# A change to a kernel

A Trainium2 kernel in Tile. Each change is traced through the code before it is run; then its result is given, and at the end why.

## The inputs

From the reference program:

~~~python
D_MODEL = 2048
BATCH = 1
SEQ = 512
DEPTH = 1
DEC_BATCH = 8
DEC_SEQ = 4
PAST_LEN = 2048
PAGE_SIZE = 128
N_META = 16
WINDOW = 128
BLOCK = 128
A_HEADS = 16
A_KV_HEADS = 4
A_GROUP = A_HEADS // A_KV_HEADS
A_HEAD_DIM = 64
A_ROT_DIM = A_HEAD_DIM // 4
A_ROPE_THETA = 500000.0
A_WIDTH = A_HEADS * A_HEAD_DIM
A_KV_WIDTH = A_KV_HEADS * A_HEAD_DIM
R_HEADS = 8
R_KEY_DIM = 128
R_VAL_DIM = 256
R_QK_WIDTH = R_HEADS * R_KEY_DIM
R_V_WIDTH = R_HEADS * R_VAL_DIM
R_ROPE_THETA = 10000.0
R_CHUNK = 128
EPS = 1e-6
GN_EPS = 1e-5
NEG_INF = -1e30
SPLITS = (A_WIDTH, A_KV_WIDTH, A_KV_WIDTH, A_WIDTH, R_QK_WIDTH, R_QK_WIDTH, R_V_WIDTH, R_V_WIDTH, D_MODEL, D_MODEL)
SPLIT_POINTS = tuple(int(s) for s in np.cumsum(SPLITS)[:-1])
IN_WIDTH = sum(SPLITS)
kernel_name = "hybrid_swa_sink_retention_meta_step"
_first_inputs = setup_inputs
_narrow_inputs = setup_inputs
~~~

The reference program's inputs, by name, type and shape:

~~~text
x_prompt: float32 [1, 512, 2048]
x_sample: float32 [8, 4, 2048]
cache_win_k: float32 [1, 8, 128, 4, 64]
cache_win_v: float32 [1, 8, 128, 4, 64]
state_ret: float32 [1, 8, 8, 128, 256]
meta_tokens: float32 [16, 2048]
norm_gain: float32 [1, 2048]
w_in: float32 [1, 2048, 12800]
q_norm_gain: float32 [1, 64]
k_norm_gain: float32 [1, 64]
attn_sinks: float32 [1, 16]
ret_gn_gain: float32 [1, 2048]
ret_gn_bias: float32 [1, 2048]
w_branch_attn: float32 [1, 1024, 2048]
w_branch_ret: float32 [1, 2048, 2048]
w_out: float32 [1, 2048, 2048]
~~~

## The kernel

This version passes the check below. Parts that the changes do not touch are left out, as marked.

~~~python
from contextlib import ExitStack
import numpy as np
import concourse.bass as bass
import concourse.tile as tile
from concourse import mybir
from concourse._compat import with_exitstack
F32 = mybir.dt.float32
F32R = mybir.dt.float32r
AF = mybir.ActivationFunctionType
ALU = mybir.AluOpType
AX = mybir.AxisListType
P = 128
D = 2048
NK = 16
SEQ = 512
NS = 32
NM = 16
TF = 560
TC = 544
NEG = -1e30
RH = 8
LG = np.log(1.0 - np.exp(np.linspace(np.log(1.0 / 32), np.log(1.0 / 512), RH))).astype(np.float32)
C_QA, C_KA, C_VA, C_ZA = 0, 1024, 1280, 1536
C_QR, C_KR, C_VR, C_ZR, C_GA, C_GR = 2560, 3584, 4608, 6656, 8704, 10752
def rope_angles(pos, rot, theta):
    half = rot // 2
    arg = np.float32(-np.log(theta) * 2.0) * np.arange(half, dtype=np.float32) / np.float32(rot)
    inv = np.exp(arg.astype(np.float64))
    ang = pos.astype(np.float32)[:, None] * inv.astype(np.float32)[None, :]
    a = ang.astype(np.float64)
    return np.cos(a).astype(np.float32), np.sin(a).astype(np.float32)
def shape_tables():
    f = np.float32
    t = {}
    t["c_ident"] = np.eye(P, dtype=f)
    pos = np.concatenate([16 + np.arange(SEQ), 2048 + np.tile(np.arange(4), 8), np.arange(NM)])
    pad = np.zeros(5 * P, np.int64)
    pad[:TF] = pos
    c, s = rope_angles(pad, 16, 500000.0)
    cc = np.concatenate([c, c], 1).reshape(5, P, 16).transpose(1, 0, 2)
    ss = np.concatenate([-s, s], 1).reshape(5, P, 16).transpose(1, 0, 2)
    t["c_arope"] = np.ascontiguousarray(np.stack([cc, ss], 1)).reshape(P, 160)
    c, s = rope_angles(pos, 128, 10000.0)
    t["c_rcos"] = np.ascontiguousarray(np.concatenate([c, c], 1).T)
    t["c_rsin"] = np.ascontiguousarray(np.concatenate([s, -s], 1).T)
    q = np.arange(P)[:, None]
    j = np.arange(P)[None, :]
    t["c_mask"] = np.concatenate(
        [np.where(j > q, 0, NEG), np.zeros((P, NM)), np.where(j <= q, 0, NEG), np.zeros((P, NM))],
        1).astype(f)
    sm = np.full((8, P, 176), NEG, f)
    for b in range(8):
        for g in range(4):
            for r in range(32):
                row = 32 * g + r
                tt = r % 4
                if r >= 16:
                    sm[b, row] = 0
                    continue
                sm[b, row, :128] = np.where(np.arange(128) > tt, 0, NEG)
                sm[b, row, 128 + 4 * b:128 + 4 * b + tt + 1] = 0
                sm[b, row, 160:176] = 0
    t["c_smask"] = sm
    sel = np.zeros((16, P), f)
    for g in range(4):
        for r in range(16):
            sel[4 * g + r // 4, 32 * g + r] = 1
    t["c_sel"] = sel
    lg = LG.astype(np.float64)
    ks = 128.0 ** -0.5
    rel = np.arange(P)[None, :] - np.arange(P)[:, None]
    dec = np.where(rel[None] >= 0, np.exp(np.maximum(rel, 0)[None] * lg[:, None, None]), 0.0) * ks
    qd = np.exp((np.arange(P)[None, :] + 1.0) * lg[:, None])
    t["c_dec"] = dec.astype(f)
    t["c_qdec"] = qd.astype(f)
    sd = np.zeros((RH, P, P), np.float64)
    for b in range(8):
        for t1 in range(4):
            for t2 in range(t1 + 1):
                col = 32 * (b % 4) + 4 * (b // 4) + t1
                for r in range(3):
                    sd[:, 32 * r + 4 * b + t2, col] = np.exp((t1 - t2) * lg) * ks
    t["c_sdec"] = sd.astype(f)
    wk = np.zeros((P, 2, RH), np.float64)
    wk[:, 0] = np.exp((127.0 - np.arange(P))[:, None] * lg[None]) * ks
    wk[:96, 1] = np.exp((3.0 - np.arange(96) % 4)[:, None] * lg[None]) * ks
    wk[96:112, 1] = np.exp((15.0 - np.arange(16))[:, None] * lg[None]) * ks
    mb = ((np.arange(P)[:, None] % 32) // 4 == np.arange(8)[None, :]) & (np.arange(P) < 96)[:, None]
    t["c_small"] = np.concatenate([wk.reshape(P, 16), mb], 1).astype(f)
    return t
TABLES = shape_tables()
@with_exitstack
def hybrid_step(ctx: ExitStack, tc: tile.TileContext, A, O):
    nc = tc.nc
    NSLOT = 50
    NLATE = 27
    NRAW = 6
    NSPL = 6
    W_AHEAD = 3
    NACT = 4
    LAG = 2
    D2, D3, D4, DQ = 2, 4, 3, 5
    ctx.enter_context(tc.manual_schedule())
    const = ctx.enter_context(tc.tile_pool(name="const", bufs=1))
    slotp = ctx.enter_context(tc.tile_pool(name="slotp", bufs=NSLOT))
    spl = ctx.enter_context(tc.tile_pool(name="spl", bufs=NSPL))
    k4 = ctx.enter_context(tc.tile_pool(name="k4", bufs=NRAW))
    sm = ctx.enter_context(tc.tile_pool(name="sm", bufs=3))
    dram = ctx.enter_context(tc.tile_pool(name="dram", bufs=1, space=bass.MemoryType.DRAM))
    st_setup, st_att, st_ret = ExitStack(), ExitStack(), ExitStack()
    pmain = ctx.enter_context(tc.tile_pool(name="pmain", bufs=2, space=bass.MemoryType.PSUM))
    psetup = st_setup.enter_context(tc.tile_pool(name="psetup", bufs=4, space=bass.MemoryType.PSUM))
    att = st_att.enter_context(tc.tile_pool(name="att", bufs=1))
    pools = {}
    def slot(dt=F32, name="slot"):
        return slotp.tile([P, TF], dt, tag="slot", name=name)
    def t4(dt=F32, name="t4"):
        return k4.tile([P, 1024], dt, tag="k4", name=name)
    def psb(name="psb"):
        return pools["side"].tile([P, 512], F32, tag="ps", name=name)
    def psmain(name="pm"):
        return pmain.tile([P, 2, 512], F32, tag="pm", name=name)
    def cst(shape, name, src=None, dt=F32):
        t = const.tile(shape, dt, name=name)
        if src is not None:
            nc.sync.dma_start(t, src)
        return t
    def tr(out, in_, n=P):
        nc.tensor.transpose(out, in_, ident[:n, :n])
    def split(hi, lo, src, eng=nc.vector):
        nc.scalar.activation(out=hi, in_=src, func=AF.Copy)
        eng.tensor_tensor(out=lo, in0=src, in1=hi.bitcast(F32), op=ALU.subtract)
    def r3(ap, n):
        return ap.rearrange("p (a n) -> p a n", n=n)
    a_scr = dram.tile([8, P, TC], F32, name="a_scr")
    m_scr = dram.tile([NK, P, TC], F32, name="m_scr")
    g_scr = dram.tile([NK, P, TC], F32, name="g_scr")
    r_scr = dram.tile([NK, P, TC], F32, name="r_scr")
    s_scr = dram.tile([NK, P, TC], F32, name="s_scr")
    nhalf = cst([P, 16], "nhalf")
    nc.gpsimd.memset(nhalf, -0.5)
    ss = cst([P, 5, 4], "xss")
    nc.gpsimd.memset(ss, 0.0)
    xparts = [[] for _ in range(5)]
    xp = A["x_prompt"][0].rearrange("(i p) d -> i p d", p=P)
    def load_x(i, cs=range(4)):
        for c in cs:
            t = slot(name="xin")
            nc.sync.dma_start(t[:, :512], xp[i][:, c * 512:c * 512 + 512])
            xparts[i].append(t[:, :512])
    ident = const.tile([P, P], F32, name="ident")
    gains_r = const.tile([48, P], F32, name="gains_r")
    def load_ext():
        xparts[4] = []
        for c in range(2):
            t = t4(name="xext")
            cs = slice(c * 1024, c * 1024 + 1024)
            nc.sync.dma_start(t[0:NS], A["x_sample"].rearrange("b t d -> (b t) d")[:, cs])
            nc.sync.dma_start(t[NS:48], A["meta_tokens"][:, cs])
            xparts[4] += [t[:48, :512], t[:48, 512:1024]]
    def rsqrt(out, in_, scale, eps, n):
        p = in_.shape[0]
        nc.vector.tensor_scalar(out=out, in0=in_, scalar1=scale, scalar2=eps, op0=ALU.mult, op1=ALU.add)
        nc.gpsimd.tensor_tensor(out=out, in0=out, in1=nhalf[:p, :n], op=ALU.pow)
    gains = cst([P, 48], "gains")
    xrs = cst([P, 5], "xrs")
    def sq(i, c):
        n = P if i < 4 else 48
        junk = att.tile([P, 512], F32, name="xjunk", bufs=2)
        x = xparts[i][c]
        if c % 2 == 0:
            nc.scalar.activation(out=junk[:n, :512], in_=x, func=AF.Square, accum_out=ss[:n, i, c:c + 1])
        else:
            nc.vector.scalar_tensor_tensor(out=junk[:n, :512], in0=x, scalar=1.0, in1=x, op0=ALU.mult,
                                           op1=ALU.mult, accum_out=ss[:n, i, c:c + 1])
    def norm(i):
        n = P if i < 4 else 48
        r = xrs[:, i:i + 1]
        nc.vector.tensor_reduce(out=r, in_=ss[:, i], axis=AX.X, op=ALU.add)
        rsqrt(r, r, 1.0 / D, 1e-6, 1)
        for c in range(4):
            x = xparts[i][c]
            if c == 3:
                nc.scalar.activation(out=x, in_=x, func=AF.Copy, scale=r[:n])
            else:
                nc.vector.tensor_scalar(out=x, in0=x, scalar1=r[:n], scalar2=None, op0=ALU.mult)
    XH, XL = [], []
    def make_x(k, half):
        if half == 0:
            XH.append(slot(F32R, "xh"))
            XL.append(slot(F32R, "xl"))
        px = psetup.tile([P, 512], F32, tag="px", name="px")
        c0, c1 = (0, 256) if half == 0 else (256, TF)
        for i in ((0, 1) if half == 0 else (2, 3, 4)):
            n = P if i < 4 else 48
            o = i * P - c0
            tr(px[:, o:o + n], xparts[i][k // 4][:, (k % 4) * P:(k % 4) * P + P], n)
        h, l = XH[k][:, c0:c1], XL[k][:, c0:c1]
        g = gains[:, k:k + 1]
        nc.scalar.activation(out=h, in_=px[:, :c1 - c0], func=AF.Copy, scale=g)
        nc.vector.scalar_tensor_tensor(out=l, in0=px[:, :c1 - c0], scalar=g, in1=h.bitcast(F32),
                                       op0=ALU.mult, op1=ALU.subtract)
    def start(j0, j1):
        load_x(0)
        nc.sync.dma_start(ident, A["c_ident"])
        for i, nm in enumerate(("norm_gain", "ret_gn_gain", "ret_gn_bias")):
            nc.sync.dma_start(gains_r[16 * i:16 * i + 16], A[nm].rearrange("o (k p) -> (o k) p", p=P))
        load_x(1)
        run_load(j0, 0)
        run_load(j0, 1)
        run_load(j1, 0)
        load_x(2)
        load_ext()
        load_x(3)
        run_load(j1, 1)
        for t, src in late_loads:
            nc.sync.dma_start(t, src)
        pg = psetup.tile([P, 512], F32, tag="px", name="pg")
        tr(pg[:, :48], gains_r, 48)
        nc.vector.tensor_copy(gains, pg[:, :48])
        for i in range(2):
            for c in range(4):
                sq(i, c)
            norm(i)
        for j in (j0, j1):
            j.cuts = ((0, 256), (256, TF))
        for k in range(3):
            make_x(k, 0)
        run_split(j0, 0)
        plan = {2: "20 21", 4: "22 23", 6: "n2", 9: "40 41", 10: "42 43", 11: "n4", 14: "30 31", 15: "32 33"}
        for k in range(NK):
            if k + 3 < NK:
                make_x(k + 3, 0)
            if k >= LAG:
                run_mm(j0, k - LAG, (0,))
            for o in plan.get(k, "").split():
                if o[0] == "n":
                    norm(int(o[1]))
                else:
                    sq(int(o[0]), int(o[1]))
            if k in (1, 5, 8):
                run_split(j0, {1: 1, 5: 2, 8: 3}[k], nc.gpsimd)
            if k in (9, 11):
                run_split(j1, {9: 0, 11: 1}[k], nc.gpsimd)
        norm(3)
        for k in range(NK - LAG, NK):
            run_mm(j0, k, (0,))
        for k in range(3):
            make_x(k, 1)
        j1.ahead = 8
        for k in range(j1.ahead):
            run_mm(j1, k, (0,))
        for k in range(NK):
            run_mm(j0, k, (1,))
            if k + 3 < NK:
                make_x(k + 3, 1)
            if k in (8, 13):
                run_split(j1, {8: 2, 13: 3}[k], nc.gpsimd)
        st_setup.close()
        pools["side"] = ctx.enter_context(tc.tile_pool(name="pside", bufs=4, space=bass.MemoryType.PSUM))
        j0.evac(None)
    late_loads = []
    def lcst(shape, name, src, pool=const):
        t = pool.tile(shape, F32, name=name)
        late_loads.append((t, src))
        return t
    mask = lcst([P, 288], "mask", A["c_mask"], pool=att)
    arope = lcst([P, 2, 5, 1, 16], "arope", A["c_arope"].rearrange("p (s a o d) -> p s a o d", s=2, a=5, o=1), pool=att)
    small = lcst([P, 24], "small", A["c_small"])
    qkg = att.tile([P, 2, 1, 64], F32, name="qkg")
    late_loads.append((qkg[:, 0], A["q_norm_gain"].unsqueeze(0).to_broadcast([P, 1, 64])))
    late_loads.append((qkg[:, 1], A["k_norm_gain"].unsqueeze(0).to_broadcast([P, 1, 64])))
    sinkb = lcst([P, 16], "sinkb", A["attn_sinks"].to_broadcast([P, 16]))
    sinkr = att.tile([P, 1], F32, name="sinkr")
    sel = lcst([16, P], "sel", A["c_sel"], pool=att)
    sinkc = lcst([16, 1], "sinkc", A["attn_sinks"].rearrange("o h -> h o"), pool=att)
    class Job:
        def __init__(self, w, c0, nk, rhs, n, evac, pre=None, need=None, kdone=None):
            self.w, self.c0, self.nk, self.rhs, self.n, self.evac = w, c0, nk, rhs, n, evac
            self.pre, self.need, self.kdone, self.cuts, self.ahead = pre, need, kdone, None, 0
            self.banked, self.tile = False, None
            self.ps, self.raw = None, None
            self.nsteps = nk // 4
    class Pair:
        STEPS = ((1, 0, True), (6, 1, True), (5, 2, True), (7, 1, False), (2, 0, False), (4, 1, False), (3, 2, False))
        nsteps = 7
        bank = 0
        def __init__(self, w, c0, nk, rhs, n, evac, pre=None, need=None, func=AF.Copy):
            self.w, self.c0, self.nk, self.rhs, self.n, self.evac = w, c0, nk, rhs, n, evac
            self.pre, self.need, self.func = pre, need, func
            self.raw, self.wsp = {}, {}
            self.y, self.got = None, 0
    pair_banks = []
    borrowed = [3]
    def pair_load(job, q):
        f, k = ((0, 0), (1, 0), (1, 1), (0, 1))[q]
        kh = job.nk // 2
        t = t4(name="wraw")
        wv = job.w[k * kh * P:(k + 1) * kh * P, job.c0 + f * P:job.c0 + f * P + P].rearrange("(k p) c -> p k c", p=P)
        nc.sync.dma_start(r3(t[:, :kh * P], P), wv)
        job.raw[q] = t[:, :kh * P]
        job.got += 1
    def wsum(out, a, b):
        nc.vector.tensor_tensor(out=out, in0=a, in1=b, op=ALU.add)
    def pair_sum(job, s):
        n = job.nk // 2 * P
        r = job.raw
        if s == 0:
            r["x"] = t4(name="wsum")[:, :n]
            wsum(r["x"], r[0], r[1])
        elif s == 1:
            wsum(r[0], r["x"], r[2])
        elif s == 2:
            wsum(r[1], r[1], r[2])
        elif s == 3:
            wsum(r[0], r[0], r[3])
    def pair_split(job, s):
        n = job.nk // 2 * P
        r = job.raw
        if s == 0:
            pair_sum(job, 0)
        src = r[0] if s < 2 else r.pop({2: 1, 3: "x", 4: 3, 5: 2, 6: 0}[s])
        hi, lo = (spl.tile([P, 1024], F32R, tag="spl", name="wspl")[:, :n] for _ in range(2))
        split(hi, lo, src)
        job.wsp[s] = r3(hi, P), r3(lo, P)
        pair_sum(job, s + 1)
    def pair_step(job, s):
        if s == 0:
            if not pair_banks:
                pair_banks.extend(psb(f"pp{i}") for i in range(4))
            c = Pair.bank
            Pair.bank += 3
            job.ps = [pair_banks[(c + i) % 4][:, :job.n] for i in range(3)]
            job.y = job.pre()
        n = job.n
        form, bank, fresh = Pair.STEPS[s]
        wh, wl = job.wsp.pop(s)
        kh = job.nk // 2
        seq = [(wh, k, q) for k in range(kh) for q in range(2)] + [(wl, k, 0) for k in range(kh)]
        for i, (w, k, q) in enumerate(seq):
            nc.tensor.matmul(job.ps[bank], w[:, k], job.rhs(form, k)[q], start=fresh and i == 0,
                             stop=i == len(seq) - 1, skip_group_check=True)
            if i % 6 == 5:
                clock[0] += 1
                side_step()
        a, b, d = job.ps
        (y0a, y0b), (y1a, y1b) = ((y[:, :n], y[:, n:2 * n]) for y in job.y)
        if s == 0:
            nc.scalar.activation(out=y1a, in_=a, func=AF.Copy)
        elif s == 1:
            nc.vector.tensor_tensor(out=y0b, in0=b, in1=y1a, op=ALU.add)
        elif s == 3:
            nc.vector.tensor_tensor(out=y1b, in0=b, in1=y1a, op=ALU.add)
            nc.vector.scalar_tensor_tensor(out=y1b, in0=d, scalar=-1.0, in1=y1b, op0=ALU.mult, op1=ALU.subtract)
        elif s == 4:
            nc.scalar.activation(out=y0a, in_=a, func=job.func)
        elif s == 5:
            nc.vector.scalar_tensor_tensor(out=y1a, in0=b, scalar=-1.0, in1=y1a, op0=ALU.mult, op1=ALU.subtract)
        elif s == 6:
            nc.vector.tensor_tensor(out=y0b, in0=d, in1=y0b, op=ALU.add)
        job.evac(s)
    def run_load(job, hf):
        if isinstance(job, Pair):
            return pair_load(job, hf)
        if hf == 0:
            job.raw, job.wsp = job.raw or {}, {}
        raw = t4(name="wraw")
        wv = job.w[hf * 8 * P:(hf + 1) * 8 * P, job.c0:job.c0 + P].rearrange("(k p) c -> p k c", p=P)
        nc.sync.dma_start(r3(raw, P), wv)
        job.raw[hf] = raw
    def run_split(job, s, eng=nc.vector):
        if isinstance(job, Pair):
            return pair_split(job, s)
        if s == 0 and job.pre:
            job.pre()
        src = r3(job.raw[s // 2], P)[:, 4 * (s % 2):4 * (s % 2) + 4]
        wt = spl.tile([P, 2, 4, P], F32R, tag="spl", name="wspl")
        hi, lo = wt[:, 0], wt[:, 1]
        split(hi, lo, src, eng)
        job.wsp[s] = hi, lo
        if s % 2 == 1:
            job.raw.pop(s // 2)
    def run_mm(job, k, hs=(0, 1)):
        if k == 0 and not job.ps:
            if job.banked:
                job.ps = [pair_banks[(Pair.bank + h) % 4] for h in range(2)]
                Pair.bank += 2
            else:
                t = job.tile = psmain("pproj")
                job.ps = [t[:, h] for h in range(2)]
        ps = job.ps
        cuts = job.cuts or ((0, job.n), (job.n, 2 * job.n))
        wh, wl = (w[:, k % 4] for w in job.wsp[k // 4])
        xh, xl = job.rhs(k)
        st, en = k == 0, k == job.nk - 1
        for w, x, a, e in ((wh, xh, st, False), (wh, xl, False, False), (wl, xh, False, en)):
            for h in hs:
                c0, c1 = cuts[h]
                nc.tensor.matmul(ps[h][:, :c1 - c0], w, x[:, c0:c1], start=a, stop=e)
    waiting, active = [], []
    clock = [0]
    def side_add(gen, delay=2):
        waiting.append([gen, clock[0] + delay])
    def side_step(nact=NACT, force=False):
        while waiting and len(active) < nact:
            active.append(waiting.pop(0))
        best = None
        for e in list(active):
            if e[1] <= clock[0] or force:
                if best is None or e[1] < best[1]:
                    best = e
                if not force:
                    break
        if best is None:
            return bool(active)
        try:
            d = next(best[0])
            best[1] = clock[0] + (d or 2)
        except StopIteration:
            active.remove(best)
        return True
    def side_drain(cond=lambda: False):
        while not cond() and (active or waiting):
            side_step(force=True)
    def run_jobs(jobs):
        steps = [(j, s) for j in jobs for s in range(j.nsteps)]
        loads = [(j, h) for j in jobs for h in range(4 if isinstance(j, Pair) else j.nsteps // 2)]
        start(jobs[0], jobs[1])
        loaded, done_ = 4, 8
        def held(job, s):
            return 2 if isinstance(job, Pair) else 1
        def lacking(job, s):
            return isinstance(job, Pair) and job.got < (3 if s < 2 else 4)
        def load_more():
            nonlocal loaded
            while loaded < len(loads):
                job = loads[loaded][0]
                live = sum(len(j.raw) for j in seen if j.raw)
                if isinstance(job, Pair):
                    spare = any(isinstance(j, Pair) and j.raw and not j.begun for j in seen + [job])
                    if live + spare >= NRAW - borrowed[0]:
                        return
                elif live >= 3:
                    return
                if job not in seen:
                    job.begun = False
                    job.raw = {}
                    seen.append(job)
                run_load(*loads[loaded])
                loaded += 1
        seen = [jobs[0], jobs[1]]
        for i, (j, s) in enumerate(steps):
            if i < 4:
                continue
            while done_ <= min(i + W_AHEAD, len(steps) - 1):
                if sum(held(*steps[q]) for q in range(i, done_ + 1)) > NSPL:
                    break
                load_more()
                if lacking(*steps[done_]):
                    if done_ > i:
                        break
                    side_drain(lambda: done.get("late"))
                    load_more()
                run_split(*steps[done_])
                steps[done_][0].begun = True
                done_ += 1
                load_more()
            seen[:] = [q for q in seen if q.raw or not getattr(q, "begun", True)]
            if isinstance(j, Pair):
                if s == 0 and j.need:
                    side_drain(j.need)
                pair_step(j, s)
                continue
            if s == 0 and j.need:
                side_drain(j.need)
            for k in range(4 * s, 4 * s + 4):
                run_mm(j, k, (1,) if k < j.ahead else (0, 1))
                if j.kdone:
                    j.kdone(k)
                if k == j.nk - 1:
                    j.evac(j.ps if j.banked else j.tile[:, :, :j.n])
                clock[0] += 1
                side_step()
                if k % 2:
                    side_step()
    def xr(k):
        return XH[k], XL[k]
    def evac_copy(ps, dst, n):
        nc.scalar.activation(out=r3(dst[:, :2 * n], n), in_=ps, func=AF.Copy)
    KH, KL = [None] * 4, [None] * 4
    done = {}
    rt = {}
    kxT = att.tile([P, 2, 48], F32, name="kxT")
    V4 = att.tile([P, 1024], F32, name="v4a")
    V4v = r3(V4, 256)
    vx = att.tile([48, 256], F32, name="vx")
    vz = att.tile([P, 4, 2, 64], F32, name="vz")
    nc.gpsimd.memset(vz, 0.0)
    vms = att.tile([P, 4, P], F32R, name="vms")
    qz = att.tile([P, 1024], F32, name="qz")
    qzv = qz.rearrange("p (b g c) -> p b g c", b=8, g=4)
    nc.gpsimd.memset(qz, 0.0)
    szs = att.tile([P, 8, 32], F32, name="szs")
    def to_tokens(raw, next_):
        kt = att.tile([P, 5, P], F32, tag="kt", name="kt", bufs=2)
        pa, pb = psb("pta"), psb("ptb")
        for i in range(4):
            tr(pa[:, i * P:i * P + P], raw[:, i * P:i * P + P])
        w = next_
        tr(pb[:w, :P], raw[:, SEQ:SEQ + w])
        nc.gpsimd.memset(kt[:, 4], 1.0)
        nc.scalar.activation(out=kt[:, 0:4], in_=r3(pa, P), func=AF.Copy)
        nc.vector.tensor_copy(kt[:w, 4], pb[:w, :P])
        return kt
    def norm_rope(kt, which):
        kv = kt.rearrange("p a (h d) -> p (a h) d", d=64)
        k4d = kt.rearrange("p a (h d) -> p a h d", d=64)
        sq = att.tile([P, 10, 64], F32, tag="sq", name="sq", bufs=1)
        nc.scalar.activation(out=sq, in_=kv, func=AF.Square)
        rs = sm.tile([P, 10, 1], F32, name="rs")
        rs2 = rs.rearrange("p a o -> p (a o)")
        nc.vector.tensor_reduce(out=rs2, in_=sq, axis=AX.X, op=ALU.add)
        rsqrt(rs2, rs2, 1.0 / 64, 1e-6, 10)
        yield 6
        nc.vector.tensor_tensor(out=kv, in0=kv, in1=rs.to_broadcast([P, 10, 64]), op=ALU.mult)
        nc.vector.tensor_tensor(out=kv, in0=kv, in1=qkg[:, which].to_broadcast([P, 10, 64]), op=ALU.mult)
        t1 = att.tile([P, 5, 2, 16], F32, name="rt1")
        t2 = att.tile([P, 5, 2, 16], F32, name="rt2")
        cc = arope[:, 0].to_broadcast([P, 5, 2, 16])
        nc.vector.tensor_tensor(out=t1, in0=k4d[:, :, :, 0:16], in1=cc, op=ALU.mult)
        for a, b in ((0, 8), (8, 0)):
            s = arope[:, 1, :, :, a:a + 8].to_broadcast([P, 5, 2, 8])
            nc.vector.tensor_tensor(out=t2[:, :, :, a:a + 8], in0=k4d[:, :, :, b:b + 8], in1=s, op=ALU.mult)
        nc.vector.tensor_tensor(out=k4d[:, :, :, 0:16], in0=t1, in1=t2, op=ALU.add)
    def k_side(n, raw):
        kt = to_tokens(raw, 48)
        yield 3
        yield from norm_rope(kt, 1)
        yield 6
        pk, pe = [psb("pk"), psb("pk2")], psb("pke")
        for i in range(4):
            o = pk[i // 2]
            c = 144 * (i % 2)
            tr(o[:, c:c + P], kt[:, i])
            if i < 3:
                nc.tensor.transpose(o[:, c + P:c + 144], kt[NS:48, 4], ident[NS:48, NS:48])
        tr(pe[:, :48], kt[:48, 4], 48)
        nc.vector.tensor_copy(kxT[:, n], pe[:, :48])
        for j in range(2):
            kh, kl = (att.tile([P, TF], F32R, tag="kk", name=q, bufs=8) for q in ("kh", "kl"))
            src = slice(64 * j, 64 * j + 64)
            for d in (slice(0, 64), slice(64, 128)):
                for c, w in ((0, 288), (288, 272)):
                    nc.scalar.activation(out=kh[d, c:c + w], in_=pk[c // 288][src, :w], func=AF.Copy)
            for d in (slice(0, 64), slice(64, 128)):
                for c, w in ((0, 288), (288, 272)):
                    nc.vector.tensor_tensor(out=kl[d, c:c + w], in0=pk[c // 288][src, :w],
                                            in1=kh[d, c:c + w].bitcast(F32), op=ALU.subtract)
# ... lines 559 to 564 left out
    def v_side(n, raw):
        pa, pb = psb("pva"), psb("pvb")
        for i in range(4):
            tr(pa[:, i * P:i * P + P], raw[:, i * P:i * P + P])
        tr(pb[:48, :P], raw[:, SEQ:TF])
        yield
        cs = slice(n * P, n * P + P)
# ... lines 572 to 585 left out
    def pair_side(i, raw, get_sz):
# ... lines 587 to 595 left out
        Q = []
# ... lines 597 to 612 left out
    def block_side(i, blk, Q, st, get_sz):
        g = i // 2
        nkeys = 272 if blk else 144
        c0 = 144 * (blk - 1) if blk else 0
        m0 = 0 if blk else 144
        ko, mo = (144, P) if blk else (0, P)
        tt = slot(name="ptile")
        pt3 = r3(tt[:, :2 * nkeys], nkeys)
        mx = sm.tile([P, 2], F32, name="mx")
        sums = sm.tile([P, 2], F32, name="sums")
        for j in range(2):
            ps = psb("psc")
            lq = Q[j][:, blk * P:blk * P + P]
            nc.tensor.matmul(ps[:, :nkeys], lq, KH[g][:, c0:c0 + nkeys], start=True, stop=False)
            nc.tensor.matmul(ps[:, :nkeys], lq, KL[g][:, c0:c0 + nkeys], start=False, stop=True)
            nc.vector.tensor_tensor_reduce(out=pt3[:, j], in0=ps[:, :nkeys], in1=mask[:, m0:m0 + nkeys],
                                           scale=0.125, scalar=sinkb[:, 2 * i + j:2 * i + j + 1],
                                           op0=ALU.add, op1=ALU.max, accum_out=mx[:, j:j + 1])
        yield 2
        nmx = sm.tile([P, 2], F32, name="nmx")
        es = sm.tile([P, 2], F32, name="es")
# ... lines 634 to 645 left out
        pc = sm.tile([P, 4, 2, NM], F32, tag="s512", name="pc", bufs=9)
        nc.gpsimd.tensor_copy(pc, pt3[:, :, mo:mo + NM].unsqueeze(1).to_broadcast([P, 4, 2, NM]))
        yield D3
        pT = psb("pT")
# ... lines 650 to 653 left out
        PT = slot(name="PT")
        a0 = 0 if blk else P
        nc.scalar.activation(out=r3(PT[:, :512], 256)[:, :, a0:], in_=r3(pT, 256)[:, :, a0:], func=AF.Copy)
        yield D4
# ... lines 658 to 663 left out
        for src, rh in ((V4v[:, max(blk - 1, 0), gs], 0), (V4v[:, blk, gs], P)):
            if rh == 0 and blk == 0:
                continue
            for j in range(2):
                o = po[64 * j:64 * j + 64, blk * P:blk * P + P]
                nc.tensor.matmul(o, src, PT[:, j * 256 + rh:j * 256 + rh + P],
                                 start=("s", j) not in st, stop=False, skip_group_check=True)
                st["s", j] = True
        pM = psb("pM")
# ... lines 673 to 680 left out
        yield 4
        nc.tensor.matmul(po, vms[:, g], st["ms"][:, :512], start=False, stop=True, skip_group_check=True)
        sz = get_sz()
        nc.vector.tensor_tensor(out=sz[:, :512], in0=po, in1=sz[:, :512], op=ALU.mult)
        nc.gpsimd.tensor_copy(szs[:, i], sz[:, 512:TC])
        nc.sync.dma_start(a_scr[i][:, 0:512], sz[:, :512])
        done["o", i] = True
    def sample_load(b2):
        t, m = att.tile([P, 1024], F32, name="kvc", bufs=2), slot(name="smk")
        tv = t.rearrange("p (s b d) -> p s b d", s=2, b=2)
        for q, nm in enumerate(("k", "v")):
            nc.sync.dma_start(tv[:, q], A["cache_win_" + nm][0, 2 * b2:2 * b2 + 2].rearrange("b p h d -> p b (h d)"))
        mv = r3(m[:, :352], 176)
        nc.sync.dma_start(mv, A["c_smask"][2 * b2:2 * b2 + 2].rearrange("b p n -> p b n"))
        return tv[:, 0], tv[:, 1], mv
    smp = []
    def sample_work(bb, st):
        for b in range(bb, 8, 2):
# ... lines 699 to 711 left out
            mx = sm.tile([P, 1], F32, name="smx")
            sums = sm.tile([P, 1], F32, name="ssum")
            nmx = sm.tile([P, 1], F32, name="snmx")
            es = sm.tile([P, 1], F32, name="ses")
# ... lines 716 to 728 left out
            PT = slot(name="sPT")
# ... lines 730 to 735 left out
            for g in range(4):
                o = po[32 * g:32 * g + 32, 64 * b:64 * b + 64]
                nc.tensor.matmul(o, PT[:, 32 * g:32 * g + 32], vcv[:, bb, 64 * g:64 * g + 64], start=True, stop=False)
                nc.tensor.matmul(o, PT[:48, P + 32 * g:P + 32 * g + 32], vx[:, 64 * g:64 * g + 64],
                                 start=False, stop=True)
            st["n"] += 1
            if st["n"] in (2, 4):
                smp.append(sample_load(len(smp)))
    def sample_side():
# ... lines 745 to 764 left out
        oas = att.tile([P, 8, 8, 4], F32, tag="oas", name="oas", bufs=1)
# ... lines 766 to 781 left out
        pools["ret"] = st_ret.enter_context(tc.tile_pool(name="ret", bufs=1))
        for i in range(2):
            rt["qp", i] = pools["ret"].tile([P, 4, 32], F32, name=f"qpad{i}")
            rt["qd", i] = pools["ret"].tile([P, 2, 4, 32], F32, name=f"qpd{i}")
            nc.gpsimd.memset(rt["qp", i], 0.0)
            nc.gpsimd.memset(rt["qd", i], 0.0)
        for i in range(3):
            rt["rep", i] = pools["ret"].tile([P, P], F32, name=f"rep{i}")
            nc.gpsimd.memset(rt["rep", i], 0.0)
        done["ret"] = True
    def copy_windows():
        for nm in ("k", "v"):
            nc.sync.dma_start(O[f"win_{nm}_sample"][0, :, 0:124], A[f"cache_win_{nm}"][0, :, 4:128])
    w_in = A["w_in"][0]
    def job_raw(c0, n, after):
        def ev(ps):
            t = slot(name="raw")
            if job.cuts:
                for h, (a, b) in enumerate(job.cuts):
                    nc.scalar.activation(out=t[:, a:b], in_=job.ps[h][:, :b - a], func=AF.Copy)
            else:
                evac_copy(ps, t, n)
            side_add(after(t), 3)
        job = Job(w_in, c0, NK, xr, n, ev)
        return job
    szt = {}
    def job_act(c0, func, store):
        def ev(ps):
            t = slot(name="sz")
            nc.scalar.activation(out=r3(t[:, :TC], 272), in_=ps, func=func)
            store(t)
        return Job(w_in, c0, NK, xr, 272, ev)
# ... lines 814 to 818 left out
    def mark(fn):
        jobs[-1].evac = (lambda e: (lambda ps: (e(ps), fn())))(jobs[-1].evac)
# ... lines 821 to 826 left out
    def load_rope():
        rt["c"], rt["s"] = slot(name="rcos"), slot(name="rsin")
        nc.sync.dma_start(rt["c"][:, :TF], A["c_rcos"])
        nc.sync.dma_start(rt["s"][:, :TF], A["c_rsin"])
    mark(load_rope)
    def job_rope(c0, n, store):
        def ev(ps):
            o, t = slot(name="rot"), slot(name="rtmp")
            c, s = r3(rt["c"][:, :2 * n], n), r3(rt["s"][:, :2 * n], n)
            ov, tv = r3(o[:, :2 * n], n), r3(t[:, :2 * n], n)
            nc.vector.tensor_tensor(out=ov, in0=ps, in1=c, op=ALU.mult)
            nc.vector.tensor_tensor(out=tv[0:64], in0=ps[64:128], in1=s[64:128], op=ALU.mult)
            nc.vector.tensor_tensor(out=tv[64:128], in0=ps[0:64], in1=s[0:64], op=ALU.mult)
            nc.gpsimd.tensor_tensor(out=o[:, :2 * n], in0=o[:, :2 * n], in1=t[:, :2 * n], op=ALU.add)
            store(o)
        return Job(w_in, c0, NK, xr, n, ev)
    def ret_side(h, R):
# ... lines 844 to 848 left out
        def r512(dt=F32, name="r512"):
            return rp_.tile([P, P], dt, tag="r512", name=name, bufs=7)
        def r1k(dt=F32, name="r1k"):
            return rp_.tile([P, 256], dt, tag="r1k", name=name, bufs=15)
        def r2k(dt=F32, name="r2k"):
            return rp_.tile([P, 512], dt, tag="r2k", name=name, bufs=7)
# ... lines 855 to 865 left out
        for t, src in zip(reps, (kT, R["v"][0], R["v"][1])):
            nc.gpsimd.tensor_copy(r3(t[:, 0:96], NS), src[:, 512:TC].unsqueeze(1).to_broadcast([P, 3, NS]))
            nc.gpsimd.tensor_copy(t[:, 96:112], src[:, TC:TF])
        yield 4 if h else 8
        pk, pe = psb("rk"), psb("rke")
        for c in range(4):
# ... lines 872 to 892 left out
        qd = r2k(name="qd")
        nc.gpsimd.tensor_tensor(out=r3(qd, P), in0=r3(qT[:, :512], P),
                                in1=qdc.unsqueeze(1).to_broadcast([P, 4, P]), op=ALU.mult)
        qs = qT[:, 512:TC].rearrange("p (a b t) -> p a b t", a=2, t=4)
        for a in range(2):
            nc.gpsimd.tensor_copy(qp[:, :, 4 * a:4 * a + 4], qs[:, a])
            nc.gpsimd.tensor_tensor(out=qpd[:, a, :, 4 * a:4 * a + 4], in0=qs[:, a],
                                    in1=qdc[:, 0:4].unsqueeze(1).to_broadcast([P, 4, 4]), op=ALU.mult)
        yield 3
        innh, innl, qdh, qdl = (r2k(F32R, q) for q in ("innh", "innl", "qdh", "qdl"))
        nc.scalar.activation(out=innh, in_=inn, func=AF.Copy)
        nc.gpsimd.tensor_tensor(out=innl, in0=inn, in1=innh.bitcast(F32), op=ALU.subtract)
        nc.scalar.activation(out=qdh, in_=qd, func=AF.Copy)
        nc.gpsimd.tensor_tensor(out=qdl, in0=qd, in1=qdh.bitcast(F32), op=ALU.subtract)
        kwm = rp_.tile([P, 1024], F32R, name="kwm")
        kwv = r3(kwm, P)
        nc.gpsimd.tensor_tensor(out=kwv, in0=kst.bitcast(F32).unsqueeze(1).to_broadcast([P, 8, P]),
                                in1=small[:, 16:24].unsqueeze(2).to_broadcast([P, 8, P]), op=ALU.mult)
        Vh, Vl = t4(F32R, "rvh"), rp_.tile([P, 1024], F32R, name="rvl", bufs=1)
# ... lines 912 to 937 left out
        def split_state(c):
            Sh[c], Sl[c] = r1k(F32R, "Sh"), r1k(F32R, "Sl")
            split(Sh[c], Sl[c], S[c])
# ... lines 941 to 946 left out
        for c2 in range(2):
            pu = psb("ru")
            for c in (2 * c2, 2 * c2 + 1):
                cs = slice(c * P, c * P + P)
                o = pu[:, (c % 2) * 256:(c % 2) * 256 + 256]
                nc.tensor.matmul(o, kwh[:, cs], Vhv[:, c], start=True, stop=False)
                nc.tensor.matmul(o, kwh[:, cs], Vlv[:, c], start=False, stop=False)
                nc.tensor.matmul(o, kwl[:, cs], Vhv[:, c], start=False, stop=True)
            for c in (2 * c2, 2 * c2 + 1):
                S[c + 1] = r1k(name="S")
# ... lines 957 to 964 left out
        pos = psb("rso")
        nc.tensor.matmul(pos[:, :256], itr, vst, start=True, stop=False, skip_group_check=True)
        for b in range(8):
            r = 32 * (b % 4)
            nc.tensor.matmul(pos[r:r + 8, :256], qpd[:, b // 4, b % 4, 0:8], Sts[b // 4][:, b % 4], start=False,
                             stop=b >= 4, skip_group_check=True)
        yield 3
# ... lines 972 to 981 left out
        on = rp_.tile([P, 1024], F32, name="on")
        onv = r3(on, 256)
        ons = r1k(name="ons")
        def gnorm(srcs, dsts):
            k = len(srcs)
            st = sm.tile([P, 2, 6], F32, name="gst")
            mv = sm.tile([P, 2, 2], F32, name="gmv")
            rs = sm.tile([P, 2], F32, name="grs")
# ... lines 990 to 1023 left out
        if h == RH - 1:
            yield 1
            st_ret.close()
            pools["late"] = ctx.enter_context(tc.tile_pool(name="late", bufs=NLATE))
            done["late"] = True
            borrowed[0] = 0
    for h in range(RH):
        R = {"v": {}}
# ... lines 1032 to 1034 left out
            def ev(ps, R=R, n=n, h=h):
                t = slot(name="rvraw")
                evac_copy(ps, t, 280)
                R["v"][n] = t
                if n == 1:
                    side_add(ret_side(h, R))
            jobs.append(Job(w_in, C_VR + (2 * h + n) * P, NK, xr, 280, ev))
    RHI, RLO, AH, AL = [], [], [], []
    def late(dt=F32, name="late"):
        return pools["late"].tile([P, TC], dt, tag="late", name=name)
    def load_split(scr, n, hs, ls, cond, alloc=slot):
        while not cond():
            yield
        ahead = []
        for k in range(n + 2):
            if k < n:
                t = slot(name="ld")
                nc.sync.dma_start(t[:, :TC], scr[k])
                ahead.append(t)
                yield
            if k >= 2:
                t = ahead[k - 2]
                h, l = alloc(F32R, "fh"), alloc(F32R, "fl")
                split(h[:, :TC], l[:, :TC], t[:, :TC])
# ... lines 1059 to 1061 left out
    XF = []
    NPLAIN = 8
    free_late = [NLATE]
    def xtile(name):
        if free_late[0]:
            free_late[0] -= 1
            return late(F32R, name)
        return slot(F32R, name)
    def sum_forms(b11, b12, b21, b22, u, t):
        h = 272
        nc.vector.tensor_tensor(out=u[:, :h], in0=b11, in1=b12, op=ALU.subtract)
        nc.vector.scalar_tensor_tensor(out=u[:, h:TC], in0=u[:, :h], scalar=-1.0, in1=b22, op0=ALU.mult,
                                       op1=ALU.subtract)
        nc.vector.tensor_tensor(out=t[:, :h], in0=b22, in1=b12, op=ALU.subtract)
        nc.vector.scalar_tensor_tensor(out=t[:, h:TC], in0=u[:, h:TC], scalar=-1.0, in1=b21, op0=ALU.mult,
                                       op1=ALU.subtract)
    def x_forms():
# ... lines 1079 to 1081 left out
        for k in range(8):
# ... lines 1083 to 1093 left out
            for src, (p, q) in ((u, (5, 6)), (t, (7, 4))):
                hi, lo = xtile("xfh"), xtile("xfl")
                split(hi[:, :TC], lo[:, :TC], src[:, :TC])
                f[p] = hi[:, :h], lo[:, :h]
                f[q] = hi[:, h:TC], lo[:, h:TC]
                yield 1
            XF.append(f)
    pending = []
    def flush():
        while pending:
            pending.pop(0)()
    def gate_pair(c0, func, scr, n, gate=None):
        t = {}
        def pre():
            t["y"] = [slot(name="gy") for _ in range(2)]
            return t["y"]
        def store(i):
            y = t["y"][i][:, :TC]
            if gate:
                nc.vector.tensor_tensor(out=y, in0=y, in1=t["r"][i][:, :TC], op=ALU.mult)
            nc.sync.dma_start(scr[n + i], y)
        def last():
            y = t["y"][0][:, 272:TC]
            nc.scalar.activation(out=y, in_=y, func=func)
            store(0)
        def steps(s):
# ... lines 1120 to 1125 left out
            if s == 6:
# ... lines 1127 to 1129 left out
                if job is gates[-1]:
                    last()
                else:
                    pending.append(last)
            if s == 0 and job is gates[-1]:
                side_add(load_split(a_scr, 8, AH, AL, lambda: True, late))
        job = Pair(w_in, c0 + n * P, NK, lambda p, k: XF[k][p], 272, steps, pre=pre,
                   need=lambda: len(XF) == 8, func=func)
        return job
    def gate_store(n):
        def f(t):
            r = slot(name="rv")
            nc.sync.dma_start(r[:, :TC], r_scr[n])
            nc.vector.tensor_tensor(out=t[:, :TC], in0=t[:, :TC], in1=r[:, :TC], op=ALU.mult)
            nc.sync.dma_start(r_scr[n], t[:, :TC])
        return f
# ... lines 1146 to 1154 left out
    def ftile(dt, name):
        if free_slots[0]:
            free_slots[0] -= 1
            return slot(dt, name)
        return late(dt, name)
    RF = []
    def load_forms(scr, nkh, forms):
        h = 272
        borrowed[0] = 2
        for k in range(nkh):
# ... lines 1165 to 1175 left out
            for src, (p, q) in ((t2, (2, 3)), (u, (5, 6)), (t, (7, 4))):
                hi, lo = ftile(F32R, "fh"), ftile(F32R, "fl")
                split(hi[:, :TC], lo[:, :TC], src[:, :TC])
                f[p] = hi[:, :h], lo[:, :h]
                f[q] = hi[:, h:TC], lo[:, h:TC]
                yield 3
            forms.append(f)
        borrowed[0] = 0
    def job_ya(n):
        t = {}
        def pre():
            t[0] = slot(name="sga")
            nc.sync.dma_start(t[0][:, :TC], s_scr[n])
        def ev(ps):
            tv = r3(t[0][:, :TC], 272)
            nc.vector.tensor_tensor(out=tv, in0=ps, in1=tv, op=ALU.mult)
            nc.sync.dma_start(m_scr[n], t[0][:, :TC])
        return Job(A["w_branch_attn"][0], n * P, 8, lambda k: (AH[k], AL[k]), 272, ev, pre=pre,
                   need=lambda: len(AH) == 8)
# ... lines 1195 to 1199 left out
    MH, ML = [], []
    def mtile(name):
        return slot(F32R, name)
    def split_m(k):
        h, l = mtile("mh"), mtile("ml")
        split(h[:, :TC], l[:, :TC], M32[k][:, :TC])
        MH.append(h)
        ML.append(l)
    def job_yr(q):
        t = {}
        end = q == NK // 2 - 1
        def pre():
            t["y"] = [late(name="y") for _ in range(2)]
            return t["y"]
        def fetch():
            t["s"], t["m"] = [slot(name="sgl") for _ in range(2)], [late(name="m1l") for _ in range(2)]
            for i in range(2):
                nc.sync.dma_start(t["s"][i][:, :TC], g_scr[2 * q + i])
                nc.sync.dma_start(t["m"][i][:, :TC], m_scr[2 * q + i])
        def finish(i):
            y, m = t["y"][i][:, :TC], t["m"][i][:, :TC]
            nc.vector.tensor_tensor(out=y, in0=y, in1=t["s"][i][:, :TC], op=ALU.mult)
            nc.vector.tensor_tensor(out=m, in0=m, in1=y, op=ALU.add)
            if q in AWAY:
                nc.sync.dma_start(m_scr[2 * q + i], m)
            else:
                M32[2 * q + i] = t["m"][i]
        def steps(s):
# ... lines 1228 to 1247 left out
    AWAY = (4, 5)
# ... lines 1249 to 1251 left out
    OF = []
    NPO = 4
# ... lines 1254 to 1256 left out
    def otile(name):
        if free_out[0]:
            free_out[0] -= 1
            return slot(F32R, name)
        return late(F32R, name)
    def out_forms():
# ... lines 1263 to 1266 left out
        for k in range(8):
# ... lines 1268 to 1274 left out
            for src, (p, q) in ((u, (5, 6)), (t, (7, 4))):
                hi, lo = otile("ofh"), otile("ofl")
                split(hi[:, :TC], lo[:, :TC], src[:, :TC])
                f[p] = hi[:, :h], lo[:, :h]
                f[q] = hi[:, h:TC], lo[:, h:TC]
                yield 2
            OF.append(f)
        borrowed[0] = 0
    def out_load(n):
        cs = slice(n * P, n * P + 256)
        x = [late(name="xres") for _ in range(2)]
        for i in range(2):
            nc.sync.dma_start(r3(x[i][:, :512], 256),
                              A["x_prompt"][0, 256 * i:256 * i + 256, cs].rearrange("(b p) c -> p b c", p=P))
        xs = slot(name="xs")
        nc.sync.dma_start(xs[:NS, :256], xsm[:, cs])
        return x + [xs]
# ... lines 1292 to 1331 left out
    def job_out(n):
        def ev(ps):
            y = oy[n] = late(name="oy")
            for h in range(2):
                nc.scalar.activation(out=y[:, 272 * h:272 * h + 272], in_=ps[h][:, :272], func=AF.Copy)
            if n % 2:
                side_add(out_side(n - 1, [oy.pop(n - 1), oy.pop(n)], ox.pop(n - 1)))
            else:
                ox[n] = out_load(n)
        job = Job(A["w_out"][0], n * P, NK, lambda k: (MH[k], ML[k]), 272, ev, need=lambda: len(MH) == NK)
        job.banked = True
        return job
    def out_pair(n):
        t = {}
        def pre():
            t["y"] = [late(name="oy") for _ in range(2)]
            return t["y"]
        def steps(s):
            if s == 2:
                t["x"] = out_load(n)
            if n == NK - 2:
                if s == 5:
                    side_add(out_last(n, t["y"], t["x"]), 4)
                if s == 6:
                    done["last"] = True
            elif s == 6:
                side_add(out_side(n, t["y"], t["x"]), 4)
        return Pair(A["w_out"][0], n * P, NK, lambda p, k: OF[k][p], 272, steps, pre=pre, need=lambda: len(OF) == 8)
    mark_last = jobs[-1].evac
    def with_forms(s):
        mark_last(s)
        if s == 6:
            side_add(out_forms())
# ... lines 1365 to 1371 left out
_INS = ["x_prompt", "x_sample", "cache_win_k", "cache_win_v", "state_ret", "meta_tokens", "norm_gain", "w_in",
        "q_norm_gain", "k_norm_gain", "attn_sinks", "ret_gn_gain", "ret_gn_bias", "w_branch_attn",
        "w_branch_ret", "w_out"]
_OUTS = [("y_prompt", (1, 512, 2048)), ("y_sample", (8, 4, 2048)), ("win_k_prompt", (1, 1, 128, 4, 64)),
# ... lines 1376 to 1378 left out
def kernel(**inputs):
    import concourse.bacc as bacc
    from concourse.bass_utils import run_bass_kernel_spmd
    nc = bacc.Bacc("TRN2", target_bir_lowering=False, num_devices=1, dynamic_dma_scratch_size=1024)
    arrays, ins, outs = {}, {}, {}
    for name in _INS:
        arrays[name] = np.ascontiguousarray(inputs[name])
    arrays.update(TABLES)
    for name, a in arrays.items():
        ins[name] = nc.dram_tensor(name, a.shape, mybir.dt.from_np(a.dtype), kind="ExternalInput").ap()
    for name, shape in _OUTS:
        outs[name] = nc.dram_tensor("o_" + name, shape, F32, kind="ExternalOutput").ap()
# ... lines 1391 to 1395 left out
~~~

## The check

Each version is built for the chip and then run in the instruction-level simulator with its race detector on. The run must end, and the outputs must be finite and agree with the reference within bounds. A version can fail by a data race, a semaphore race, a deadlock, NaN or inf, wrong values, a read of memory that it has not written, or a refusal by the build. The simulator fills memory that was never written with NaN and refuses most reads of bytes that still belong to an earlier tile. Tile gives a tile its slot at its first write; tiles of one tag take their slots in the order in which the code first writes them, while other ready work may be reordered; a deadlock over slots is found when the kernel is built.

## Change 1, to the kernel above

~~~diff
--- before.py
+++ after.py
@@ -211,8 +211,8 @@
         run_load(j1, 0)
         load_x(2)
         load_ext()
+        run_load(j1, 1)
         load_x(3)
-        run_load(j1, 1)
         for t, src in late_loads:
             nc.sync.dma_start(t, src)
         pg = psetup.tile([P, 512], F32, tag="px", name="pg")
@@ -240,22 +240,21 @@
                     sq(int(o[0]), int(o[1]))
             if k in (1, 5, 8):
                 run_split(j0, {1: 1, 5: 2, 8: 3}[k], nc.gpsimd)
-            if k in (9, 11):
-                run_split(j1, {9: 0, 11: 1}[k], nc.gpsimd)
+            if k in (9, 11, 13):
+                run_split(j1, {9: 0, 11: 1, 13: 2}[k], nc.gpsimd)
         norm(3)
         for k in range(NK - LAG, NK):
             run_mm(j0, k, (0,))
         for k in range(3):
             make_x(k, 1)
-        j1.ahead = 8
+        j1.ahead = 16
+        run_split(j1, 3, nc.gpsimd)
         for k in range(j1.ahead):
             run_mm(j1, k, (0,))
         for k in range(NK):
             run_mm(j0, k, (1,))
             if k + 3 < NK:
                 make_x(k + 3, 1)
-            if k in (8, 13):
-                run_split(j1, {8: 2, 13: 3}[k], nc.gpsimd)
         st_setup.close()
         pools["side"] = ctx.enter_context(tc.tile_pool(name="pside", bufs=4, space=bass.MemoryType.PSUM))
         j0.evac(None)
~~~

### Trace

1. The diff, hunk by hunk.
 - Hunk 1 moves `run_load(j1, 1)` (one `k4` tile, a sync-queue DMA) ahead of `load_x(3)` (four `slot` tiles).
 - Hunk 2a adds `run_split(j1, 2, nc.gpsimd)` at k = 13 of the first loop: one `spl` tile.
 - Hunk 2b raises `j1.ahead` from 8 to 16 and calls `run_split(j1, 3, nc.gpsimd)` before the ahead loop: another `spl` tile.
 - Hunk 2c deletes the splits of j1 parts 2 and 3 from the loop that runs `run_mm(j0, k, (1,))`.

2. Hunk 1, tag `k4`, `bufs=NRAW` = 6. The first writes were j0 half 0, j0 half 1, j1 half 0, two `xext`, then j1 half 1: six tiles. `load_x` draws from `slot`, so the `k4` order is unchanged and six tiles fit in six slots. The moved DMA writes its own tile, and both its readers (j1 splits 2 and 3) come later. This closes.

3. `j1.ahead = 16`: are the right operands ready? `run_mm(j1, k, (0,))` reads `x[:, 0:256]` through cuts `((0, 256), (256, TF))`. Those columns come from `make_x(k, 0)`, and the first loop issues it for k + 3 up to 15, so all 16 exist. The bank is `t[:, 0]` of j1's own `psmain` tile; `pm` has two bufs, one each for j0 and j1. In `run_jobs`, `(1,) if k < j.ahead` then gives only half 1 for all 16 k, so half 0 receives each k once, start at k = 0 and stop at k = 15. `done_ = 8` still matches eight splits already made. This closes.

4. Raw data for the earlier splits: split 2 reads `job.raw[1]` columns for k 8..11, split 3 those for 12..15, and only `s % 2 == 1` pops it. Split 2 precedes split 3, so the key is present. This closes too.

5. Now tag `spl`, `bufs=NSPL` = 6. Each `run_split` of a Job takes one tile `[P, 2, 4, P]`. First writes in the new code order:
 - j0 part 0 (before the loop): slot 0
 - j0 part 1 (k = 1): slot 1
 - j0 part 2 (k = 5): slot 2
 - j0 part 3 (k = 8): slot 3
 - j1 part 0 (k = 9): slot 4
 - j1 part 1 (k = 11): slot 5
 - j1 part 2 (k = 13): seventh tile, needs a freed slot
 - j1 part 3 (before the ahead loop): eighth tile, needs another.

6. Question: which of the six is finished at k = 13? j0 part p is read by `run_mm(j0, k, (0,))` for k = 4p..4p+3, and again by `run_mm(j0, k, (1,))` for the same k in the last loop, through `job.wsp[k // 4]`, which is never popped for a Job. So j0 part 0 has its last read at k = 3 of the `(1,)` loop, and part 1 at k = 7. j1 parts 0 and 1 are read by the ahead loop and again for half 1 in `run_jobs`, later still. No tile is free at k = 13.

7. Earlier code for comparison of the count: split 2 stood at k = 8 of the `(1,)` loop, after j0's `(1,)` matmuls for k = 0..3, and split 3 at k = 13, after those for 4..7. Six slots sufficed because two were retired before each reuse.

8. Can the seventh tile simply be late without harm? Its first write is `nc.scalar.activation(out=hi, ...)`. That must await the last matmul on j0 part 0. In the new order TensorE meets `run_mm(j1, 8, (0,))`, which reads the seventh tile, before any `run_mm(j0, k, (1,))`. The kernel enters `tc.manual_schedule()`, and the Trainium skill states that matmuls start and complete in program order, only weight loads being pulled ahead.
 The cycle: activation for j1 part 2 → release of j0 part 0 → `run_mm(j0, 3, (1,))` → behind `run_mm(j1, 8, (0,))` → the activation.

9. Does a second cycle exist without TensorE order? The `(1,)` matmuls read columns 256 to 560 from `make_x(k, 1)`, whose `h` is written by `nc.scalar.activation`, issued after the blocked split activation on ScalarE. The skill gives that engine a strict FIFO queue. So `run_mm(j0, 0, (1,))` waits on ScalarE, and ScalarE waits for it. The same ring closes independently, and the eighth tile repeats it with j0 part 1.

10. Block-side, gate and output lines left out lie after this point and do not alter it.

11. Forecast: the operands, PSUM halves and raw tiles hold, but eight live `spl` tiles meet six slots and the needed release lies behind the consumers. The cycle is fixed by code order on every schedule, so a slot deadlock, expected at build, comes first.

Verdict before the run: it deadlocks (chance of passing: 3 in 100).

### Result

The version deadlocked.

~~~text
DeadlockException: Deadlock detected!
Tile wspl_401 (needed by I-402, InstActivation from kernel.py::131) is waiting for a slot of tag 'spl' of pool 'spl' (bufs=6); all of that tag's slots are held by wspl_225, wspl_242, wspl_294, wspl_334, wspl_351, wspl_385.
Tile wraw_687 (needed by I-688, InstDMACopy from kernel.py::368) is waiting for a slot of tag 'k4' of pool 'k4' (bufs=6); all of that tag's slots are held by wraw_153, wraw_657, wraw_659, wraw_661, xext_147, xext_150.
If the tiles on a line above must be live at the same time, raise bufs= for their tag or give some of them another tag.
  line 1390, in kernel: with tile.TileContext(nc) as tc:
~~~

## Why change 1 failed

Another version passed the same check. Against the failing version:

~~~diff
--- before.py
+++ after.py
@@ -222,6 +222,7 @@
             for c in range(4):
                 sq(i, c)
             norm(i)
+        j1.spare = 2
         for j in (j0, j1):
             j.cuts = ((0, 256), (256, TF))
         for k in range(3):
@@ -277,7 +278,7 @@
         def __init__(self, w, c0, nk, rhs, n, evac, pre=None, need=None, kdone=None):
             self.w, self.c0, self.nk, self.rhs, self.n, self.evac = w, c0, nk, rhs, n, evac
             self.pre, self.need, self.kdone, self.cuts, self.ahead = pre, need, kdone, None, 0
-            self.banked, self.tile = False, None
+            self.banked, self.tile, self.spare = False, None, 0
             self.ps, self.raw = None, None
             self.nsteps = nk // 4
     class Pair:
@@ -373,8 +374,11 @@
         if s == 0 and job.pre:
             job.pre()
         src = r3(job.raw[s // 2], P)[:, 4 * (s % 2):4 * (s % 2) + 4]
-        wt = spl.tile([P, 2, 4, P], F32R, tag="spl", name="wspl")
-        hi, lo = wt[:, 0], wt[:, 1]
+        if s < 4 - job.spare:
+            wt = spl.tile([P, 2, 4, P], F32R, tag="spl", name="wspl")
+            hi, lo = wt[:, 0], wt[:, 1]
+        else:
+            hi, lo = (r3(att.tile([P, TF], F32R, tag="kk", name="wspk", bufs=8)[:, :512], P) for _ in range(2))
         split(hi, lo, src, eng)
         job.wsp[s] = hi, lo
         if s % 2 == 1:
~~~

The fault is a count over the `spl` tag. Each Job `run_split` takes one `spl` tile, and `NSPL = 6`. The changed `start` makes eight splits (four of j0, four of j1) before the loop with `run_mm(j0, k, (1,))`. The message lists six holders and a seventh tile, `wspl_401`, wanted by I-402, an InstActivation: by code order likely the first write of j1 part 2, placed at k = 13.

No holder can be released. j0 part 0 is read again by `run_mm(j0, k, (1,))` for k = 0..3, and j1 parts 0 and 1 are read again in `run_jobs`. With `j1.ahead = 16`, `run_mm(j1, 8, (0,))` needs part 2 and stands ahead of those j0 matmuls on TensorE. The `make_x(k, 1)` activations they need also stand behind the waiting split on ScalarE. Before the change, splits 2 and 3 came at k = 8 and 13 of the second loop, after releases.

The `k4` line is likely a consequence: its holders include both `xext` tiles, which `make_x(k, 1)` reads, and `wraw_153`, likely j1's second half.

The repair keeps 16 ahead. `j1.spare = 2` sends j1 parts 2 and 3, two tiles each, to tag `kk` (`bufs=8`), leaving six in `spl`. This cures the cycle. The rule is in the message: a tile waits while all slots of its tag are held.

On a chip. The build stops while the instructions are being ordered, so no program exists and nothing reaches a chip.

The trace in hindsight. The forecast was right. Step 6 decided it, after step 5's count: "No tile is free at k = 13" matches the six named holders, and the seventh tile's writer is an InstActivation, as step 8 expected. The message names the slot wait but not the ring through TensorE or ScalarE; steps 8 and 9 derive those from issue order. The eighth tile of step 9 is not run, since the build stopped at the seventh; the passing version keeps both j1 parts 2 and 3 out of `spl`. The `k4` wait was not forecast, but step 2's count of six start-up tiles stands: the waiting `wraw_687` is a later load. No step rested on left-out lines.

To carry over. When a change moves tile-allocating steps ahead of the loop that retires older tiles of the same tag, count the live tiles against `bufs` at the new place, and check whether the releasing reads now sit behind a consumer of the waiting tile.
